# A change to a kernel

A Trainium2 kernel in raw Bass. Each change is traced through the code before it is run; then its result is given, and at the end why.

## The inputs

From the reference program:

~~~python
D_MODEL = 2048
BATCH = 1
SEQ = 256
DEPTH = 1
DA_HEADS = 4
DA_HD = 64
DA_W = DA_HEADS * 2 * DA_HD
SW_HEADS = 8
SW_KV = 2
SW_HD = 64
WINDOW = 128
SW_QW = SW_HEADS * SW_HD
SW_KW = SW_KV * SW_HD
MB_HEADS = 8
MB_HD = 64
MB_W = MB_HEADS * MB_HD
MB_BLOCK = 256
MB_TOPK = 3
MB_CHUNK = 32
Q_BLOCK = 128
N_BUCKETS = 32
MAX_DIST = 128
N_ATT_HEADS = DA_HEADS + SW_HEADS + MB_HEADS
N_BRANCH = 3
IN_W = 3 * DA_W + SW_QW + 2 * SW_KW + 3 * MB_W + N_BRANCH * D_MODEL
D_FF = 5632
CONV_W = 3
EPS = 1e-6
DEPTH_2 = 2
SB_HEADS = 8
SB_HEAD_DIM = 128
SB_WIDTH = SB_HEADS * SB_HEAD_DIM
POOL_WINDOWS = (2, 4, 8, 16)
POOL_GROUPS = len(POOL_WINDOWS)
POOL_WIDTH = D_MODEL - SB_WIDTH
POOL_GROUP_DIM = POOL_WIDTH // POOL_GROUPS
MIX_WIDTH = SB_WIDTH + POOL_WIDTH
EVEN_IN = 4 * SB_WIDTH + 2 * POOL_WIDTH
BLOCK_Q = 128
RWKV_HEAD_DIM = 64
RWKV_HEADS = D_MODEL // RWKV_HEAD_DIM
DECAY_LORA = 96
ICLR_LORA = 96
GN_EPS = 64e-5
L2_EPS = 1e-12
LN_EPS = 1e-5
N_EVEN = (DEPTH_2 + 1) // 2
def setup_inputs(seed=0):
    out = dict(first_inputs(seed))
    for name, value in second_inputs(seed + 1).items():
        if name != "x":
            out[name + "_2"] = value
    return out
def setup_inputs(seed=0):
    import zlib
    import numpy as np
    out = dict(_drawn_inputs(seed))
    spreads = {}
    factors = {'diff_subln_g': 3.129,
     'sinks': 5.254,
     'post_mix_g': 2.949,
     'pre_ffn_g': 3.091,
     'post_ffn_g': 4.315,
     'conv_b': 2.994,
     'od_w1_2': 8.0,
     'od_w2_2': 8.0,
     'od_a0_2': 7.562,
     'od_k_k_2': 23.03,
     'od_k_a_2': 4.981,
     'od_gn_w_2': 6.75,
     'od_gn_b_2': 25.304}
    for name, (base, spread) in spreads.items():
        noise = np.random.default_rng([zlib.crc32(name.encode()), seed]).standard_normal(out[name].shape)
        drawn = base * np.exp(spread * noise) if base else spread * noise
        out[name] = __import__('jax').numpy.asarray(drawn.astype(out[name].dtype))
    for name, factor in factors.items():
        out[name] = (out[name] * factor).astype(out[name].dtype)
    return out
~~~

## The kernel

This version passes the check below. Parts that the changes do not touch are left out, as marked.

~~~python
import math
from contextlib import ExitStack
import numpy as np
import concourse.bass as bass
from concourse import mybir
F32 = mybir.dt.float32
F32R = mybir.dt.float32r
ALU = mybir.AluOpType
ACT = mybir.ActivationFunctionType
AX = mybir.AxisListType
D = 2048
KT = D // 128
S = 256
D_FF = 5632
FT_TILES = D_FF // 128
PANEL = 512
# ... lines 17 to 26 left out
def bucket_rows():
# ... lines 28 to 35 left out
    rows = np.zeros((128, 384), np.float32)
    rows[bucket, i] = 1.0
    rows[:32, dist < 0] = 0.0
    rows[32] = dist < 0
    rows[33] = dist >= 128
    return rows
def constant_tables():
# ... lines 43 to 48 left out
    t = {"ident": eye, "flip": flip, "buckets": bucket_rows(), "marks": marks}
# ... lines 50 to 82 left out
class Job:
    def __init__(self, name, weights, panels, chunks, stationary, looped):
        self.name, self.panels, self.chunks = name, panels, chunks
# ... lines 86 to 88 left out
        self.g0 = self.p0 = 0
    def place(self, g0, p0):
        self.g0, self.p0 = g0, p0
        return g0 + self.panels * self.chunks, p0 + self.panels
def build(nc, a, segments="ABCD"):
# ... lines 94 to 101 left out
    def sem(name):
        if name not in semaphores:
            semaphores[name] = ctx.enter_context(nc.semaphore(name))
        return semaphores[name]
# ... lines 106 to 110 left out
    raw = [at(f"raw{i}", [128, 4, PANEL], F32, 8 * i) for i in range(4)]
    wh = [at(f"w_high{i}", [128, 2, PANEL], F32R, 32 + 4 * i) for i in range(4)]
    wl = [at(f"w_low{i}", [128, 2, PANEL], F32R, 48 + 4 * i) for i in range(4)]
    AHEAD = 3
    X = at("X", [128, 2, D], F32, 64)
    ident = at("ident", [128, 128], F32, 80)
# ... lines 117 to 123 left out
    PS = [ctx.enter_context(nc.psum_tensor(f"bank{i}", [128, 512], F32)) for i in range(8)]
    jobs = []
    plan = {}
    def add_job(name, weights, panels, chunks, stationary, looped):
        j = Job(name, weights, panels, chunks, stationary, looped)
        g, p = (jobs[-1].g0 + jobs[-1].panels * jobs[-1].chunks,
                jobs[-1].p0 + jobs[-1].panels) if jobs else (0, 0)
        j.place(g, p)
        jobs.append(j)
        plan[name] = j
    def kview(w):
        return w.rearrange("(k p) n -> p k n", p=128)
    def chunk_of(g):
        for j in jobs:
            if g < j.g0 + j.panels * j.chunks:
                return j, (g - j.g0) // j.chunks, (g - j.g0) % j.chunks
        return None, 0, 0
    def width_of(g):
        j, p, _ = chunk_of(g)
        return 0 if j is None else j.weights(p)[3]
    def load_weights(sp):
        for j in jobs:
            def one(p, g, c, wait=True, slot=0):
# ... lines 147 to 149 left out
                sp.dma_start(raw[slot][:, :, 0:width],
                             w[:, k0 + 4 * c:k0 + 4 * c + 4, bass.ds(col, width)]
                             ).then_inc(sem(f"raw_loaded{slot}"), 16)
            if not j.looped:
                for p in range(j.panels):
                    for c in range(j.chunks):
# ... lines 156 to 158 left out
                        g = j.g0 + p * j.chunks + c
                        one(p, g, c, g >= 4, g % 4)
            else:
                first = 0
                if j.g0 == 0:
                    for p in range(j.looped):
                        for c in range(j.chunks):
                            g = p * j.chunks + c
                            one((0, p), g, c, g >= 4, g % 4)
                    first = 1
                with sp.Fori(first, j.panels // j.looped) as i:
                    for q in range(j.looped):
                        for c in range(j.chunks):
                            n = q * j.chunks + c
                            one(i * j.looped + q if j.looped == 1 else (i, q),
                                i * (j.looped * j.chunks) + (j.g0 + n), c, True, n % 4)
    def split_high(act, u, n, width, first_uses):
# ... lines 176 to 178 left out
        if not (isinstance(u, int) and u < 4):
            act.wait_ge(sem("w_used"), u - 3)
        act.activation(wh[n % 4][:, :, 0:width], raw_half, ACT.Copy).then_inc(sem("w_high_made"), 1)
# ... lines 182 to 186 left out
    def split_units(eng, high, j, first, count, i=None):
        for m in range(first + AHEAD, first + AHEAD + count):
            n = 2 * j.g0 + m
            if i is None:
                w = width_of(n // 2)
                if not w or n == 2 * plan["odd_out"].g0 + AHEAD:
# ... lines 193 to 197 left out
            else:
                per = j.looped * j.chunks
                last = j.g0 + (j.panels // j.looped - 1) * per + m // 2
                if not width_of(last):
                    raise ValueError("a looped job cannot end the stream")
                if high:
                    split_high(eng, i * (2 * per) + n, n, PANEL, i * (4 * per) + 16 * (n // 8 + 1))
                else:
                    split_low(eng, i * (2 * per) + n, n, PANEL)
    def splits(eng, high, j, g_rel, count, i=None):
        split_units(eng, high, j, 2 * g_rel, 2 * count, i)
    def split_early(eng, high):
        n = 2 * plan["odd_out"].g0 + AHEAD
        if high:
            split_high(eng, n, n, PANEL, 16 * (n // 8 + 1))
        else:
            split_low(eng, n, n, PANEL)
    def splits_begin(eng, high):
        for n in range(AHEAD):
            if high:
# ... lines 218 to 224 stand in the diff
        pe.wait_ge(sem("acc_free"), P + 1)
        for c in range(j.chunks):
            hi, lo, k0 = j.stationary(p_static, c)
            for half in range(2):
                n = (2 * (j.g0 + (p_static if isinstance(p_static, int) else p_static[1]) * j.chunks + c) + half) % 4
                pe.wait_ge(sem("w_low_made"), g * 2 + (2 * c + half + 1))
                for k in (2 * half, 2 * half + 1):
                    if ready is not None:
                        ready(c, k)
                    for t in range(2):
                        xh = hi[:, k0 + k, 128 * t:128 * t + 128]
                        xl = lo[:, k0 + k, 128 * t:128 * t + 128]
                        b = acc[t][:, 0:width]
                        pe.matmul(b, xh, wh[n][:, k % 2, 0:width], start=(c == 0 and k == 0), stop=False)
                        pe.matmul(b, xh, wl[n][:, k % 2, 0:width], start=False, stop=False)
# ... lines 240 to 245 stand in the diff
        if free is not None:
            free()
# ... lines 248 to 258 stand in the diff
        if ready_first is not None:
            ready_first(None, None)
        with pe.Fori(0, j.panels // j.looped) as i:
# ... lines 262 to 268 stand in the diff
                    splits(act, True, j, c, 1)
# ... lines 270 to 276 stand in the diff
        per = j.looped * j.chunks
        with act.Fori(0, j.panels // j.looped) as i:
            for q in range(j.looped):
                splits(act, True, j, q * j.chunks, j.chunks, i)
                evacuate(act, j, (i, q), i * per + (j.g0 + (q + 1) * j.chunks),
                         lambda t: out((i, q), t), None if free is None else lambda: free((i, q)))
                if post:
                    post((i, q))
    def run_vec(vec, j, post=None, each=None):
        if not j.looped:
            for p in range(j.panels):
                for c in range(p * j.chunks, (p + 1) * j.chunks):
                    splits(vec, False, j, c, 1)
                    if each:
                        each(c)
                if post:
                    post(p)
            return
        with vec.Fori(0, j.panels // j.looped) as i:
            for q in range(j.looped):
                splits(vec, False, j, q * j.chunks, j.chunks, i)
                if post:
                    post((i, q))
    def panel_number(j, p):
        return j.p0 + p if isinstance(p, int) else p[0] * j.looped + (j.p0 + p[1])
    def panel_index(j, p):
        return p if isinstance(p, int) else p[0] * j.looped + p[1]
    class Turn:
        count = high = 0
        def __init__(self, tiles, split):
            self.tiles, self.split = tiles, split
            self.first, self.first_high = Turn.count, Turn.high
# ... lines 309 to 311 left out
    def turn_pe(pe, turn, src, ready):
        for n in range(turn.tiles // 2):
            m = turn.first + n
            ready(n)
            if m >= 4:
                pe.wait_ge(sem("turned_read"), m - 3)
            for k in range(2):
                for t in range(2):
                    tr = pe.transpose(PS[4 + m % 4][:, 256 * k + 128 * t:256 * k + 128 * t + 128],
                                      src(2 * n + k, t), ident[:, :])
            tr.then_inc(sem("turned"), 1)
    def turn_high(act, turn, out, scale=None):
        for n in range(turn.tiles // 2):
            m = turn.first + n
            act.wait_ge(sem("turned"), m + 1)
            bank = PS[4 + m % 4]
            if scale is None or scale(2 * n) is None:
                act.activation(out[:, 2 * n:2 * n + 2, :], bank[:, :], ACT.Copy
                               ).then_inc(sem("x_high_made"), 1)
            else:
                act.activation(out[:, 2 * n, :], bank[:, 0:256], ACT.Copy, scale=scale(2 * n))
                act.activation(out[:, 2 * n + 1, :], bank[:, 256:512], ACT.Copy,
                               scale=scale(2 * n + 1)).then_inc(sem("x_high_made"), 1)
    def turn_low(vec, turn, hi, lo, scale=None):
        for n in range(turn.tiles // 2):
            m = turn.first + n
            vec.wait_ge(sem("x_high_made"), turn.first_high + n + 1)
            bank = PS[4 + m % 4]
            if scale is None or scale(2 * n) is None:
                vec.tensor_tensor(lo[:, 2 * n:2 * n + 2, :],
                                  bank[:, :].rearrange("p (k s) -> p k s", k=2),
                                  hi[:, 2 * n:2 * n + 2, :].bitcast(F32), ALU.subtract
                                  ).then_inc(sem("turned_read"), 1)
            else:
# ... lines 346 to 350 left out
                op.then_inc(sem("turned_read"), 1)
    def turned_ready(pe, turn):
        def ready(c, k):
            if c is None:
                pe.wait_ge(sem("turned_read"), turn.first + turn.tiles // 2)
            elif k % 2 == 0:
                pe.wait_ge(sem("turned_read"), turn.first + 2 * c + k // 2 + 1)
        return ready
    class Root:
        count = 0
        def __init__(self, col, width, n, eps):
            self.at = slice(col, col + width)
            self.n, self.eps = n, eps
            self.first = Root.count
# ... lines 365 to 369 left out
    def root_act(act, r):
        act.wait_ge(sem("mean_made"), r.first + 1)
        act.activation(stat[:, r.at], stat[:, r.at], ACT.Sqrt).then_inc(sem("root_made"), 1)
    def root_vec_2(vec, r):
        vec.wait_ge(sem("root_made"), r.first + 1)
        vec.reciprocal(stat[:, r.at], stat[:, r.at]).then_inc(sem("inverse_made"), 1)
        vec.wait_ge(sem("inverse_made"), r.first + 1)
    def square_sums(act, src, cols, junk, ready):
        ready()
# ... lines 379 to 389 left out
    def start_act(act):
        act.dma_start(X[:, :, :], XR).then_inc(sem("x_loaded"), 16)
        act.dma_start(ident[:, :], table("ident")).then_inc(sem("start_loaded"), 16)
        for n, (name, rows) in enumerate((("pre_mix_g", 16), ("pre_ffn_g", 16))):
# ... lines 394 to 402 left out
    def start_pe(pe):
        pe.wait_ge(sem("start_loaded"), 16 * 8)
        pe.transpose(PS[4][:, 0:128], vec_in[:, :], ident[:, :])
        for i in range(4):
            tr = pe.transpose(PS[5][:, 88 * i:88 * i + 88], conv_in[:, i, :], ident[0:88, 0:88])
        tr.then_inc(sem("gains_turned"), 1)
        pe.wait_ge(sem("gains_ready"), 1)
    def start_vec(vec):
        vec.memset(small[:, :], 0.0).then_inc(sem("acc_free"), 2)
# ... lines 412 to 421 left out
    PR = [at(f"a_probs{i}", [128, 384], F32, PH + 92 + 1.5 * i) for i in range(2)]
# ... lines 423 to 436 left out
    BR = [at(f"a_branch{i}", [128, 2, PANEL], F32, PH + 104 + 4 * i) for i in range(2)]
    BG = [at(f"a_gate_bias{i}", [128, PANEL], F32, PH + 112 + 2 * i) for i in range(2)]
# ... lines 439 to 446 left out
    if "A" in segments:
        w_in_v = kview(a["w_in"][0])
        add_job("qkv", lambda p: (w_in_v, 0, PANEL * p, PANEL if p < 7 else 256), 8, 4,
                lambda p, c: (xh, xl, 4 * c), 0)
        add_job("gates", lambda p: (w_in_v, 0, ((p if isinstance(p, int) else p[0] * 2 + p[1]) * PANEL) + GATES, PANEL),
                12, 4, lambda p, c: (xh, xl, 4 * c), 2)
        w_branch = [kview(a[n][0]) for n in ("w_oa", "w_ob", "w_oc")]
        add_job("branches", lambda p: (w_branch[p % 3], 0, PANEL * (p // 3), PANEL), 12, 1,
                lambda p, c: (yh, yl, 4 * (p % 3)), 0)
        w_out_v = kview(a["w_out"][0])
        add_job("mix_out", lambda p: (w_out_v, 0, PANEL * p, PANEL), 4, 4,
# ... lines 458 to 472 left out
    def a_pool(gp):
# ... lines 474 to 484 left out
        for h in range(20):
            if h >= 4:
                gp.wait_ge(sem("scores"), last_use[h - 4] + 1)
            for q, (c, w) in enumerate(((0, 128), (128, 256))):
                src = bass.AP(tensor=bias_rows.tensor, offset=384 * h + 128 * (1 - q), ap=[[1, 128], [1, w]])
# ... lines 490 to 492 left out
        for p in range(12):
            if p >= 2:
                gp.wait_ge(sem("gate_biased"), p - 1)
            gp.dma_start(BG[p % 2][:, :], a["b_gate"][0, PANEL * p:PANEL * p + PANEL].partition_broadcast(128)
# ... lines 497 to 504 left out
    def a_pe(pe):
        turn_pe(pe, TA_h, lambda k, t: XN[:, t, 128 * k:128 * k + 128], lambda n: pe.wait_ge(sem("x_normed"), 1))
# ... lines 507 to 509 left out
        run_pe(pe, plan["qkv"], turned_ready(pe, TA_h))
        jq = plan["qkv"]
        def ft_ready(n):
            pe.wait_ge(sem("acc_free"), jq.p0 + jq.panels + 2)
            if n == 6:
                pe.wait_ge(sem("k_swapped"), 1)
        turn_pe(pe, TA_f, ft_source, ft_ready)
        for i in range(len(U) + 2):
            if i < len(U):
# ... lines 519 to 521 left out
                if i == 0:
                    pe.wait_ge(sem("turned_read"), TA_f.first + 11)
# ... lines 524 to 531 left out
            if 1 <= i <= len(U):
# ... lines 533 to 536 left out
                for b in range(3):
                    tr = pe.transpose(PS[6 + n % 2][:, 128 * b:128 * b + 128], PR[n % 2][:, 128 * b:128 * b + 128],
                                      ident[:, :])
                tr.then_inc(sem("probs_transposed"), 1)
# ... lines 541 to 554 left out
        turn_pe(pe, TA_y, lambda k, t: PJ[:, t, (128 * k if k < 8 else 512 + 128 * k):(128 * k if k < 8 else 512 + 128 * k) + 128],
                y_ready)
        run_pe(pe, plan["gates"])
        run_pe(pe, plan["branches"], lambda c, k: pe.wait_ge(sem("turned_read"), TA_y.first + 6) if k == 0 else None)
        turn_pe(pe, TA_m, lambda k, t: MX[:, t, 128 * k:128 * k + 128],
                lambda n: pe.wait_ge(sem("mix_made"), 3 * (n // 2 + 1)))
        run_pe(pe, plan["mix_out"], turned_ready(pe, TA_m))
    def a_act(act):
# ... lines 563 to 568 left out
        run_act(act, plan["qkv"], lambda p, t: PJ[:, t, PANEL * p:PANEL * p + (PANEL if p < 7 else 256)])
        for i in range(len(U) + 1):
# ... lines 571 to 584 left out
            if i >= 1:
# ... lines 586 to 589 left out
                act.activation(PT[n % 2][:, :], PS[6 + n % 2][:, 0:384], ACT.Copy).then_inc(sem("probs_turned"), 1)
# ... lines 591 to 599 left out
        run_act(act, plan["gates"], lambda p, t: GA[:, t, bass.ds((p[0] * 2 + p[1]) * PANEL, PANEL)])
        jb = plan["branches"]
        def gate(p):
            n, b = p // 3, p % 3
            col = b * D + n * PANEL
            act.wait_ge(sem("gate_biased"), 12)
            act.activation(GA[:, :, col:col + PANEL], GA[:, :, col:col + PANEL], ACT.Sigmoid)
            if p >= 2:
                act.wait_ge(sem("mix_made"), p - 1)
        run_act(act, jb, lambda p, t: BR[p % 2][:, t, :], free=gate)
        turn_high(act, TA_m, mh)
        run_act(act, plan["mix_out"], lambda p, t: YA[:, t, PANEL * p:PANEL * p + PANEL])
        square_sums(act, lambda t: YA[:, t, :], 10, JK,
                    lambda: act.wait_ge(sem("acc_free"), plan["mix_out"].p0 + 4 + 2))
# ... lines 614 to 619 left out
    def a_vec(vec):
# ... lines 621 to 636 left out
        vec.scalar_tensor_tensor(out=small[:, 37:38], in0=small[:, 35:36], scalar=-0.2, in1=small[:, 34:35],
                                 op0=ALU.add, op1=ALU.subtract).then_inc(sem("a_vec"), 1)
        vec.wait_ge(sem("a_vec"), 2)
        run_vec(vec, plan["qkv"])
        jq = plan["qkv"]
        vec.wait_ge(sem("acc_free"), jq.p0 + jq.panels + 2)
        vec.tensor_copy(KS[:, :, 0:64], PJ[:, :, 2112:2176])
        vec.tensor_copy(KS[:, :, 64:128], PJ[:, :, 2048:2112]).then_inc(sem("k_swapped"), 1)
        for n in range(11):
            vec.wait_ge(sem("turned"), TA_f.first + n + 1)
            q = n in (0, 1, 4, 5, 7, 8)
            m = TA_f.first + n
            vec.tensor_scalar(FT[:, 2 * n:2 * n + 2, :], PS[4 + m % 4][:, :].rearrange("p (k s) -> p k s", k=2),
                              0.125 if q else 1.0, None, ALU.mult).then_inc(sem("turned_read"), 1)
# ... lines 651 to 700 left out
        def bias(p):
            P = panel_number(jg, p)
            vec.wait_ge(sem("acc_free"), P + 3)
            i, q = p
            vec.wait_ge(sem(f"gate_bias_loaded{q}"), i * 16 + 16)
            g = GA[:, :, bass.ds((i * 2 + q) * PANEL, PANEL)]
            vec.tensor_tensor(g, g, BG[q][:, :].unsqueeze(1).to_broadcast([128, 2, PANEL]), ALU.add
                              ).then_inc(sem("gate_biased"), 1)
        run_vec(vec, jg, bias)
        jb = plan["branches"]
        def mix(p):
            n, b = p // 3, p % 3
            vec.wait_ge(sem("acc_free"), jb.p0 + p + 3)
            g = GA[:, :, b * D + n * PANEL:b * D + n * PANEL + PANEL]
            m = MX[:, :, n * PANEL:n * PANEL + PANEL]
# ... lines 716 to 722 left out
        run_vec(vec, jb, mix)
        turn_low(vec, TA_m, mh, ml)
        run_vec(vec, plan["mix_out"])
# ... lines 726 to 746 left out
    UP = [at(f"b_up{q}", [128, 2, PANEL], F32, 64 + 4 * q) for q in range(2)]
# ... lines 748 to 753 left out
    if "B" in segments:
        w_up_v, w_down_v = kview(a["w_up"][0]), kview(a["w_down"][0])
        add_job("up", lambda p: (w_up_v, 0, p[0] * PANEL + D_FF * p[1] if not isinstance(p, int) else 0, PANEL),
                22, 4, lambda p, c: (bh, bl, 4 * c), 2)
        add_job("down", lambda p: (w_down_v, 0, PANEL * p, PANEL), 4, 11, lambda p, c: (fh, fl, 4 * c), 0)
# ... lines 759 to 768 left out
    def b_pe(pe):
        turn_pe(pe, TB_h, lambda k, t: BN[:, t, 128 * k:128 * k + 128], lambda n: pe.wait_ge(sem("b_normed"), 1))
        j = plan["up"]
        turned_ready(pe, TB_h)(None, None)
        def turn_up(i, q, first=False):
            pe.wait_ge(sem("acc_free"), i * 2 + (j.p0 + q + 3))
            for b in range(2):
                if not first:
                    pe.wait_ge(sem("convolved"), i * 4 + (2 * q + b - 3))
                bank = PS[4 + 2 * q + b]
                for k in range(2):
                    for t in range(2):
                        f = 2 * b + k
                        tr = pe.transpose(bank[:, 256 * k + 128 * t:256 * k + 128 * t + 128],
                                          UP[q][:, t, 128 * f:128 * f + 128], ident[:, :])
                tr.then_inc(sem("up_turned"), 1)
        def products(i, q):
            panel_products(pe, j, (i, q), i * 8 + (j.g0 + q * 4), i * 2 + (j.p0 + q))
# ... lines 787 to 799 left out
        run_pe(pe, plan["down"], lambda c, k: pe.wait_ge(sem("ff_low_made"), c + 1) if k == 0 else None)
    def b_act(act):
# ... lines 802 to 807 left out
        def panel(i, q, free):
            splits(act, True, j, q * 4, 4, i) if not isinstance(i, int) else splits(act, True, j, i * 8 + q * 4, 4)
            if free:
                act.wait_ge(sem("up_turned"), i * 4 + (2 * q - 2))
            evacuate(act, j, (i, q), i * 8 + (j.g0 + 4 * q + 4), lambda t: UP[q][:, t, :])
# ... lines 813 to 824 left out
        def high(i):
            act.wait_ge(sem("ff_made"), i + 1)
            act.activation(fh[:, bass.ds(i * 4, 4), :], CV[1][:, :, :], ACT.Copy).then_inc(sem("ff_high_made"), 1)
        def gate_tap(i, free):
            if free:
                act.wait_ge(sem("ff_made"), i)
            last_tap(i, 0)
        def value_tap(i, free):
            if free:
# ... lines 834 to 855 left out
        run_act(act, jd, lambda p, t: YB[:, t, PANEL * p:PANEL * p + PANEL])
        square_sums(act, lambda t: YB[:, t, :], 14, JB2, lambda: act.wait_ge(sem("acc_free"), jd.p0 + 4 + 2))
        root_act(act, RT_f)
    JB2 = at("b_squares_out", [128, 1, D], F32, PH + 24)
    def b_vec(vec):
# ... lines 861 to 868 left out
        def panel(i, q, first=0, count=4):
            at = q * 4 + first
            splits(vec, False, j, at, count, i) if not isinstance(i, int) else splits(vec, False, j, i * 8 + at, count)
        def taps(i, q, free):
            if free:
                vec.wait_ge(sem("last_tap"), i * 4 + (2 * q - 2))
            src = conv[:, :, bass.ds(i * 4 + 44 * q, 4)]
            vec.tensor_copy(CW[:, q, :, :], src).then_inc(sem("taps_ready"), 1)
            vec.wait_ge(sem("taps_ready"), i * 2 + (q + 1))
        def older_taps(i, q, between=None):
            for b in range(2):
                if b and between:
                    between()
# ... lines 882 to 897 left out
        def low(i):
            vec.wait_ge(sem("ff_high_made"), i + 1)
            vec.tensor_tensor(fl[:, bass.ds(i * 4, 4), :], CV[1][:, :, :], fh[:, bass.ds(i * 4, 4), :].bitcast(F32),
                              ALU.subtract).then_inc(sem("ff_low_made"), 1)
        def gate(i, free, between=None):
            taps(i, 0, free)
            older_taps(i, 0, between)
        def value(i, free, between=None):
            taps(i, 1, free)
            older_taps(i, 1, between)
# ... lines 908 to 927 left out
        run_vec(vec, plan["down"])
# ... lines 929 to 935 left out
    ch = at("c_x_high", [128, KT, S], F32R, PH)
    cl = at("c_x_low", [128, KT, S], F32R, PH + 16)
    PC = at("c_proj", [128, 2, 6144], F32, PH + 32)
# ... lines 939 to 945 left out
    m_ones = at("c_minus_ones", [128, 128], F32, PH + 115.5)
    before = at("c_before", [128, 128], F32, PH + 116)
    hidden = at("c_hidden", [128, 128], F32, PH + 116.5)
    PL = at("c_pooled", [128, 8, S], F32, PH + 80)
    WP = at("c_pool_weights", [128, 2, 4, 256], F32, PH + 88)
    YC = at("c_out", [128, 2, D], F32, PH + 80)
# ... lines 952 to 959 stand in the diff
    def diagonal(x):
        return x[:, :].rearrange("p (b s) -> p b s", b=3)[:, 0:3:2, :]
    def c_ready(e):
        if "B" in segments:
            e.wait_ge(sem("ffn_added"), 4)
        else:
            e.wait_ge(sem("x_loaded"), 16)
    def c_pool(gp):
        c_ready(gp)
        for g in range(4):
            gp.dma_start(pools[:, g, 0:256], table(f"pool{g}a")).then_inc(sem("c_loaded"), 16)
            gp.dma_start(pools[:, g, 256:384], table(f"pool{g}b")).then_inc(sem("c_loaded"), 16)
        gp.dma_start(prow[:, :], a["ev_pool_scale_2"][0].partition_broadcast(128)).then_inc(sem("c_loaded"), 16)
        gp.dma_start(suffix[:, :], table("suffix")).then_inc(sem("c_loaded"), 16)
        gp.dma_start(m_ones[:, :], table("minus_ones")).then_inc(sem("c_loaded"), 16)
        gp.dma_start(before[:, :], table("before")).then_inc(sem("c_loaded"), 16)
        gp.dma_start(hidden[:, :], table("hidden")).then_inc(sem("c_loaded"), 16)
        gp.wait_ge(sem("stick_values"), 8)
        for g in range(4):
            gp.dma_start(WP[:, :, g, :], a["ev_w_pool_2"][0, g].rearrange("(k p) n -> p k n", p=128)
                         ).then_inc(sem("pool_weights_loaded"), 16)
# ... lines 981 to 995 stand in the diff
                if i >= 2:
                    pe.wait_ge(sem("stick_exp"), i - 1)
                pe.matmul(bank[:, 0:256], FC[:, 8 + h, 0:128], FC[:, h, :], start=True, stop=True)
                pe.matmul(bank[:, 256:384], FC[:, 8 + h, 128:256], FC[:, h, 128:256], start=False, stop=True,
                          skip_group_check=True).then_inc(sem("stick_scores"), 1)
            if 1 <= i <= 8:
# ... lines 1002 to 1005 left out
                pe.matmul(diagonal(bank[:, 0:384]), ident[:, :], hidden[:, :].unsqueeze(1).to_broadcast([128, 2, 128]),
# ... lines 1007 to 1009 left out
            if i >= 2:
                n = i - 2
                bank, w = PS[6 + n % 2], WT[n % 2]
                pe.wait_ge(sem("stick_exp"), n + 1)
                if n >= 2:
                    pe.wait_ge(sem("mixed_made"), n - 1)
                v = [PC[:, t, 2048 + 128 * n:2048 + 128 * n + 128] for t in range(2)]
                pe.matmul(bank[:, 0:128], w[:, 0:128], v[0], start=True, stop=True)
# ... lines 1018 to 1025 stand in the diff
                          start=(k == 0), stop=True, skip_group_check=True)
# ... lines 1027 to 1054 stand in the diff
                if i >= 2:
                    act.wait_ge(sem("softplus_made"), i - 1)
                act.activation(t[:, :], PS[4 + i % 2][:, 0:384], ACT.Abs).then_inc(sem("softplus_parts"), 1)
                act.wait_ge(sem("softplus_parts"), 3 * i + 1)
                act.activation(t[:, :], t[:, :], ACT.Exp, scale=-1.0).then_inc(sem("softplus_parts"), 1)
                act.wait_ge(sem("softplus_parts"), 3 * i + 2)
                act.activation(t[:, :], t[:, :], ACT.Ln, bias=1.0).then_inc(sem("softplus_parts"), 1)
            if i >= 1:
                n = i - 1
                act.wait_ge(sem("stick_logs"), n + 1)
# ... lines 1065 to 1085 stand in the diff
                if i >= 2:
                    vec.wait_ge(sem("stick_logs"), i - 1)
                vec.scalar_tensor_tensor(out=sp[:, :], in0=PS[4 + i % 2][:, 0:384], scalar=0.0, in1=TC[i % 2][:, :],
                                         op0=ALU.max, op1=ALU.add).then_inc(sem("softplus_made"), 1)
                vec.wait_ge(sem("softplus_made"), i + 1)
                vec.tensor_tensor(diagonal(sp), diagonal(sp), mask, ALU.mult).then_inc(sem("softplus_masked"), 1)
# ... lines 1092 to 1111 stand in the diff
    NORMS = {}
    def norm_act(act, n):
        n = n if "C" in segments else 0
        act.wait_ge(sem("variance_ready"), n + 1)
        act.activation(nstat[:, 94:96], nstat[:, 94:96], ACT.Sqrt).then_inc(sem("deviation_made"), 1)
    def norm_vec(vec, y, rows, loaded, job, done, n):
# ... lines 1118 to 1124 left out
        vec.wait_ge(sem("acc_free"), job.p0 + job.panels + 2)
# ... lines 1126 to 1128 left out
        for t in range(2):
            behind(1) if t == 0 else behind(0)
            for c in range(4):
                op = vec.bn_stats(small[:, 24 * t + 6 * c:24 * t + 6 * c + 6], X[:, t, PANEL * c:PANEL * c + PANEL])
# ... lines 1133 to 1147 left out
        for i, f in enumerate((ALU.mult, ALU.add)):
            for t in range(2):
                behind(1 if i == 0 or t == 0 else 0)
                op = vec.tensor_tensor(X[:, t, :], X[:, t, :], rows[:, i, :], f)
# ... lines 1152 to 1162 left out
    DS = [at(f"d_staged{i}", [128, 2, PANEL], F32, PH + 112 + 4 * i) for i in range(2)]
    LW = [at(f"d_lora_in{i}", [128, KT, LORA], F32, PH + 80 + 6 * i) for i in range(2)]
    TH = at("d_lora", [LORA, 2, S], F32, 84)
    GW = 256
# ... lines 1167 to 1179 left out
    tk, tw, ta, tq, tr, te, tn, tb = [at(f"d_t{i}", [128, 2, GW], F32, PH + 74 + 2 * i) for i in range(8)]
# ... lines 1181 to 1202 left out
    both = d_tables[:, 7 * 64:9 * 64]
# ... lines 1204 to 1215 left out
    if "D" in segments:
        for n, (name, w) in enumerate((("r", "od_w_r_2"), ("k", "od_w_k_2"), ("v", "od_w_v_2"), ("g", "od_w_g_2"))):
            wv = kview(a[w][0])
            add_job("odd_" + name, (lambda wv: lambda p: (wv, 0, PANEL * p, PANEL))(wv), 4, 4,
                    (lambda n: lambda p, c: (dh[n % 2], dl[n % 2], 4 * c))(n), 0)
        w_oo = kview(a["od_w_o_2"][0])
        add_job("odd_out", lambda p: (w_oo, 0, PANEL * p, PANEL), 4, 4, lambda p, c: (oh, ol, 4 * c), 0)
# ... lines 1223 to 1254 left out
    def group_loads(sp):
        for par in range(2):
            sp.wait_ge(sem(f"rkvg_stored{par}"), 16 * 8)
        sp.wait_ge(sem("w_low_made"), 2 * (plan["odd_out"].g0 + 2))
# ... lines 1259 to 1285 left out
    def prep_pe(pe, n, part):
# ... lines 1287 to 1305 left out
        if part in (5, 6):
# ... lines 1307 to 1310 left out
            for j in (0, 1) if part == 5 else (2, 3):
                if j >= 2:
                    await_step(pe, "prep_act", f"turned{j - 2}", n)
                t, p = j // 2, j % 2
                for q, src in enumerate((AQ[par], tr, NEG_B[par], KH[par])):
                    tr_ = pe.transpose(PS[6 + j % 2][:, 128 * q:128 * q + 128], src[:, t, 128 * p:128 * p + 128],
                                       ident[:, :])
                tr_.then_inc(sem("prep_pe"), 1)
    def prep_act(act, n, part):
# ... lines 1320 to 1332 left out
        if part == 3:
            await_step(act, "prep_pe", "sums", n)
            cs = PS[6][:, :].rearrange("p (t n) -> p t n", t=2)
            act.activation(tr[:, :, :], cs, ACT.Exp, scale=-C)
# ... lines 1337 to 1340 left out
        if part in (5, 6):
            if part == 5 and n >= 2:
                await_step(act, "state_vec", "rx2", n - 2)
            for j in (0, 1) if part == 5 else (2, 3):
                await_step(act, "prep_pe", f"turn{j}", n)
                inc(act.activation(FR[par][:, j, :], PS[6 + j % 2][:, :], ACT.Copy))
    def prep_pool(gp, n, part):
# ... lines 1348 to 1355 left out
        if part == 3:
# ... lines 1357 to 1359 left out
            inc(gp.tensor_tensor(tr[:, :, :], r[:, :, :], tr[:, :, :], ALU.mult))
# ... lines 1361 to 1455 left out
    def level_act(act, n, k, stage):
        if stage == "T":
            for t in range(2):
                await_step(act, "level_pe", f"{k}T{t}", n)
                act.activation(XT[n % 2][t][:, :, :], level_bank(t), ACT.Copy).then_inc(sem("level_act"), 1)
# ... lines 1461 to 1580 left out
    def state_act(act, n, step):
        for name, bank, out in (("r0", 2, R0), ("w", 3, WW), ("xq", 2, XQ), ("o0", 3, O0)):
            if step == name:
                await_step(act, "state_pe", name, n)
                act.activation(out[:, :, :], PS[bank][:, :].rearrange("p (t n) -> p t n", t=2), ACT.Copy
                               ).then_inc(sem("state_act"), 1)
    def state_vec(vec, n, step):
# ... lines 1588 to 1616 left out
        if step == "ru":
# ... lines 1618 to 1621 left out
            for q in range(2):
                o = OO[:, :, :].rearrange("p t (k h e) -> p t k h e", k=2, h=2)[:, :, :, q, :]
                first = O0[:, :, :].rearrange("p t (k h e) -> p t k h e", k=2, h=2)[:, :, :, q, :]
                inc(vec.tensor_tensor(o, first, PS[4 + q][:, 0:256].rearrange("p (t k e) -> p t k e", t=2, k=2),
# ... lines 1626 to 1630 left out
    def pipeline(eng, level, state, prep, post, score):
# ... lines 1632 to 1636 left out
        for n in range(GROUPS + 1):
            for half in range(1, 11):
# ... lines 1639 to 1645 left out
                if n >= 1 and half in POST_AT:
                    post(eng, n - 1, POST_AT[half])
# ... lines 1648 to 1705 left out
    def d_pool(gp):
# ... lines 1707 to 1711 left out
        for k, name in enumerate(GEMMS):
            j = plan["odd_" + name]
            for p in range(4):
                gp.wait_ge(sem("acc_free"), j.p0 + p + 3)
                gp.dma_start(kept[k].rearrange("(t p) d -> p t d", p=128)[:, :, PANEL * p:PANEL * p + PANEL],
# ... lines 1717 to 1719 left out
        first = tables["level0"][0]
        gp.dma_start(d_tables[:, :], a["tables"][:, first:first + D_TABLES]).then_inc(sem("d_loaded"), 16)
# ... lines 1722 to 1725 left out
        for rows, n in ((STEPS_I, 40), (FIRST_I, 8)):
            gp.tensor_copy(rows[:, :, :, :].rearrange("p a h s -> p (a h) s"),
                           ident_b.unsqueeze(1).to_broadcast([128, n, 64])).then_inc(sem("identities_made"), 1)
        pipeline(gp, idle, idle, prep_pool, post_pool, idle)
        gp.wait_ge(sem("turned"), TD_o.first + 8)
# ... lines 1731 to 1734 left out
    def d_pe(pe):
        turn_pe(pe, TD_x, lambda k, t: X[:, t, 128 * k:128 * k + 128], lambda n: d_ready(pe))
# ... lines 1737 to 1742 left out
        for n, name in enumerate(GEMMS):
            run_pe(pe, plan["odd_" + name], (lambda n: lambda c, k: pe.wait_ge(sem("mix_low_made"), 4 * n + c + 1)
# ... lines 1745 to 1749 left out
        turn_pe(pe, TD_o, lambda k, t: OT[:, t, 128 * k:128 * k + 128],
                lambda n: await_step(pe, "post_pool", "out", n))
        run_pe(pe, plan["odd_out"], turned_ready(pe, TD_o))
    def d_act(act):
        def high(n, i):
            k = slice(4 * i, 4 * i + 4)
            act.wait_ge(sem("mixed"), 4 * (0, 3, 4, 5)[n] + i + 1)
            act.activation(dh[n % 2][:, k, :], MT[:, k, :], ACT.Copy).then_inc(sem("mix_high_made"), 1)
        for n in range(8):
            m = TD_x.first + n
            act.wait_ge(sem("turned"), m + 1)
            act.activation(xT[:, 2 * n:2 * n + 2, :], PS[4 + m % 4][:, :].rearrange("p (k s) -> p k s", k=2), ACT.Copy
                           ).then_inc(sem("turned_read"), 1)
# ... lines 1763 to 1766 left out
        def free(p):
            if stores[0] >= 2:
                act.wait_ge(sem(f"rkvg_stored{p % 2}"), 16 * (stores[0] // 2))
            stores[0] += 1
        def lora(i):
            act.wait_ge(sem("lora_products"), i + 1)
            act.activation(TH[:, i, :], PS[4 + i][0:LORA, 0:S], ACT.Tanh if i == 0 else ACT.Copy
                           ).then_inc(sem("lora_hidden"), 1)
        for n, name in enumerate(GEMMS):
            def post(p, n=n):
                if n == 0 and p in (1, 2):
                    lora(p - 1)
            def each(c, n=n):
                first = 12 if n == 0 else 5
# ... lines 1781 to 1787 stand in the diff
        run_act(act, plan["odd_out"], lambda p, t: YD[:, t, PANEL * p:PANEL * p + PANEL])
        norm_act(act, 1)
    def d_vec(vec):
        def shift(i):
            k = slice(4 * i, 4 * i + 4)
            vec.wait_ge(sem("turned_read"), TD_x.first + 2 * i + 2)
# ... lines 1794 to 1817 left out
        for n, name in enumerate(GEMMS):
            def each(c, n=n):
                if n == 0:
                    if c < 12:
                        mixed("wak"[c // 4], c % 4)
                    else:
                        low(1, c - 12)
                elif n < 3 and c < 4:
                    mixed(GEMMS[n + 1], c)
                elif n < 3 and 5 <= c < 9:
                    low(n + 1, c - 5)
            run_vec(vec, plan["odd_" + name], None, each)
# ... lines 1830 to 1832 left out
        run_vec(vec, plan["odd_out"])
# ... lines 1834 to 1872 left out
def kernel(**inputs):
# ... lines 1874 to 1883 left out
    args["tables"] = nc.dram_tensor("in_tables", tables.shape, F32, kind="ExternalInput").ap()
# ... lines 1885 to 1888 left out
~~~

## The check

Each version is built for the chip and then run in the instruction-level simulator with its race detector on. The run must end, and the outputs must be finite and agree with the reference within bounds. A version can fail by a data race, a semaphore race, a deadlock, NaN or inf, wrong values, a read of memory that it has not written, or a refusal by the build. The simulator fills memory that was never written with NaN and refuses most reads of bytes that still belong to an earlier tile.

## Change 1, to the kernel above

~~~diff
--- before.py
+++ after.py
@@ -218,7 +218,7 @@
                 split_high(eng, n, n, width_of(n // 2), 16)
             else:
                 split_low(eng, n, n, width_of(n // 2))
-    def panel_products(pe, j, p_static, g, P, ready=None):
+    def panel_products(pe, j, p_static, g, P, ready=None, each=None):
         width = j.weights(p_static)[3]
         par = (j.p0 + (p_static if isinstance(p_static, int) else p_static[1])) % 2
         acc = [PS[2 * par + t] for t in range(2)]
@@ -240,6 +240,8 @@
                         mm = pe.matmul(b, xl, wh[n][:, k % 2, 0:width], start=False,
                                        stop=(c == j.chunks - 1 and k == 3))
                 mm.then_inc(sem("w_used"), 1)
+            if each is not None:
+                each(c)
     def evacuate(act, j, p_static, g_end, out, free=None, f=ACT.Copy):
         width = j.weights(p_static)[3]
         par = (j.p0 + (p_static if isinstance(p_static, int) else p_static[1])) % 2
@@ -248,11 +250,12 @@
         act.wait_ge(sem("w_used"), g_end * 2)
         act.activation(out(0), PS[2 * par][:, 0:width], f)
         act.activation(out(1), PS[2 * par + 1][:, 0:width], f).then_inc(sem("acc_free"), 1)
-    def run_pe(pe, j, ready_first=None, between=None):
+    def run_pe(pe, j, ready_first=None, between=None, each=None):
         if not j.looped:
             for p in range(j.panels):
                 r = ready_first if p == 0 else None
-                panel_products(pe, j, p, j.g0 + p * j.chunks, j.p0 + p, r)
+                panel_products(pe, j, p, j.g0 + p * j.chunks, j.p0 + p, r,
+                               None if each is None else (lambda p: lambda c: each(p * j.chunks + c))(p))
                 if between:
                     between(p)
             return
@@ -262,7 +265,7 @@
             for q in range(j.looped):
                 panel_products(pe, j, (i, q), i * (j.looped * j.chunks) + (j.g0 + q * j.chunks),
                                i * j.looped + (j.p0 + q))
-    def run_act(act, j, out, free=None, post=None, each=None, f=ACT.Copy):
+    def run_act(act, j, out, free=None, post=None, each=None, f=lambda p: ACT.Copy):
         if not j.looped:
             for p in range(j.panels):
                 for c in range(p * j.chunks, (p + 1) * j.chunks):
@@ -270,7 +273,7 @@
                     if each:
                         each(c)
                 evacuate(act, j, p, j.g0 + (p + 1) * j.chunks, lambda t: out(p, t),
-                         None if free is None else lambda: free(p), f)
+                         None if free is None else lambda: free(p), f(p))
                 if post:
                     post(p)
             return
@@ -952,8 +955,9 @@
     LN = at("c_norm_rows", [128, 2, D], F32, PH + 96)
     if "C" in segments:
         w_ev = kview(a["ev_w_in_2"][0])
-        add_job("even_in", lambda p: (w_ev, 0, (p if isinstance(p, int) else p[0] * 2 + p[1]) * PANEL, PANEL),
-                12, 4, lambda p, c: (ch, cl, 4 * c), 2)
+        add_job("even_qkv", lambda p: (w_ev, 0, (p if isinstance(p, int) else p[0] * 2 + p[1]) * PANEL, PANEL),
+                6, 4, lambda p, c: (ch, cl, 4 * c), 2)
+        add_job("even_rest", lambda p: (w_ev, 0, (6 + p) * PANEL, PANEL), 6, 4, lambda p, c: (ch, cl, 4 * c), 0)
         w_eo = kview(a["ev_w_out_2"][0])
         add_job("even_out", lambda p: (w_eo, 0, PANEL * p, PANEL), 4, 4, lambda p, c: (ch, cl, 4 * c), 0)
         TC_x, TC_f, TC_m = Turn(16, True), Turn(16, False), Turn(16, True)
@@ -981,15 +985,24 @@
         gp.wait_ge(sem("mixed_made"), 12)
         for i, n in enumerate(("ln_g_2", "ln_b_2")):
             gp.dma_start(LN[:, i, :], a[n][0].partition_broadcast(128)).then_inc(sem("c_norm_loaded"), 16)
+    STICK_AT, POOL_AT = 4, 16
     def c_pe(pe):
         turn_pe(pe, TC_x, lambda k, t: X[:, t, 128 * k:128 * k + 128], lambda n: c_ready(pe))
-        run_pe(pe, plan["even_in"], turned_ready(pe, TC_x))
-        j = plan["even_in"]
-        turn_pe(pe, TC_f, lambda k, t: PC[:, t, 128 * k:128 * k + 128],
-                lambda n: pe.wait_ge(sem("acc_free"), j.p0 + j.panels + 2))
-        pe.wait_ge(sem("turned_read"), TC_f.first + 8)
-        pe.wait_ge(sem("c_loaded"), 16 * 13)
-        for i in range(8 + 2):
+        run_pe(pe, plan["even_qkv"], turned_ready(pe, TC_x))
+        def rows(n):
+            if n == 0:
+                pe.wait_ge(sem("acc_free"), plan["even_qkv"].p0 + 6 + 2)
+            m = TC_f.first + n
+            pe.wait_ge(sem("turned_read"), m - 3)
+            for k in (2 * n, 2 * n + 1):
+                for t in range(2):
+                    tr = pe.transpose(PS[4 + m % 4][:, 256 * (k % 2) + 128 * t:256 * (k % 2) + 128 * t + 128],
+                                      PC[:, t, 128 * k:128 * k + 128], ident[:, :])
+            tr.then_inc(sem("turned"), 1)
+        def stick(i):
+            if i == 0:
+                pe.wait_ge(sem("turned_read"), TC_f.first + 8)
+                pe.wait_ge(sem("c_loaded"), 16 * 13)
             if i < 8:
                 h = i
                 bank = PS[4 + i % 2]
@@ -1018,8 +1031,11 @@
                 pe.matmul(bank[:, 128:256], w[:, 128:256], v[0], start=True, stop=False)
                 pe.matmul(bank[:, 128:256], w[:, 256:384], v[1], start=False, stop=True
                           ).then_inc(sem("stick_values"), 1)
-        for g in range(4):
-            bank = PS[g]
+        def pool_sums(g):
+            bank = PS[4 + g]
+            if g == 0:
+                pe.wait_ge(sem("acc_free"), plan["even_rest"].p0 + 4 + 2)
+                pe.wait_ge(sem("mixed_made"), 8)
             for k in range(2):
                 c = 4096 + 256 * g + 128 * k
                 pe.matmul(bank[:, 256 * k:256 * k + 256], PC[:, 0, c:c + 128], pools[:, g, 0:256],
@@ -1027,28 +1043,35 @@
                 mm = pe.matmul(bank[:, 256 * k + 128:256 * k + 256], PC[:, 1, c:c + 128], pools[:, g, 256:384],
                                start=False, stop=True, skip_group_check=True)
             mm.then_inc(sem("pool_sums"), 1)
-        pe.wait_ge(sem("pool_weights_loaded"), 64)
-        for g in range(4):
+        def pool_products(g):
             bank = PS[4 + g]
+            if g == 0:
+                pe.wait_ge(sem("pool_weights_loaded"), 64)
             pe.wait_ge(sem("pooled"), g + 1)
-            if g == 0:
-                pe.wait_ge(sem("mixed_made"), 8)
-                pe.wait_ge(sem("stick_exp"), 8)
             for t in range(2):
                 for k in range(2):
                     mm = pe.matmul(bank[:, 256 * t:256 * t + 256], PL[:, 2 * g + k, 128 * t:128 * t + 128],
                                    WP[:, k, g, :], start=(k == 0), stop=(k == 1))
             mm.then_inc(sem("pool_products"), 1)
-        turn_pe(pe, TC_m, lambda k, t: PC[:, t, 128 * k:128 * k + 128], lambda n: pe.wait_ge(sem("mixed_made"), 12))
+        def each(c):
+            if c < STICK_AT:
+                rows(2 * c)
+                rows(2 * c + 1)
+            if STICK_AT <= c < STICK_AT + 10:
+                stick(c - STICK_AT)
+            if POOL_AT <= c < POOL_AT + 4:
+                pool_sums(c - POOL_AT)
+            if POOL_AT + 2 <= c < POOL_AT + 6:
+                pool_products(c - POOL_AT - 2)
+        run_pe(pe, plan["even_rest"], each=each)
+        pe.wait_ge(sem("pool_scaled"), 4)
+        turn_pe(pe, TC_m, lambda k, t: PC[:, t, 128 * k:128 * k + 128],
+                lambda n: pe.wait_ge(sem("mixed_made"), 8 if n < 4 else 5 + n))
         run_pe(pe, plan["even_out"], turned_ready(pe, TC_m))
     def c_act(act):
         turn_high(act, TC_x, ch)
-        j = plan["even_in"]
-        run_act(act, j, lambda p, t: PC[:, t, bass.ds((p[0] * 2 + p[1]) * PANEL, PANEL)])
-        act.wait_ge(sem("acc_free"), j.p0 + j.panels + 2)
-        act.activation(PC[:, :, 3072:4096], PC[:, :, 3072:4096], ACT.Silu)
-        act.activation(PC[:, :, 5120:6144], PC[:, :, 5120:6144], ACT.Silu).then_inc(sem("silu_made"), 1)
-        for i in range(8 + 1):
+        run_act(act, plan["even_qkv"], lambda p, t: PC[:, t, bass.ds((p[0] * 2 + p[1]) * PANEL, PANEL)])
+        def stick(i):
             if i < 8:
                 t = TC[i % 2]
                 act.wait_ge(sem("stick_scores"), i + 1)
@@ -1065,21 +1088,27 @@
                 if n >= 2:
                     act.wait_ge(sem("stick_values"), n - 1)
                 act.activation(WT[n % 2][:, :], PS[4 + n % 2][:, 0:384], ACT.Exp).then_inc(sem("stick_exp"), 1)
+        def each(c):
+            if STICK_AT < c <= STICK_AT + 9:
+                stick(c - STICK_AT - 1)
+        run_act(act, plan["even_rest"], lambda p, t: PC[:, t, (6 + p) * PANEL:(7 + p) * PANEL], None, None, each,
+                lambda p: ACT.Copy if p in (2, 3) else ACT.Silu)
         turn_high(act, TC_m, ch)
         run_act(act, plan["even_out"], lambda p, t: YC[:, t, PANEL * p:PANEL * p + PANEL])
         norm_act(act, 0)
     def c_vec(vec):
         turn_low(vec, TC_x, ch, cl)
-        run_vec(vec, plan["even_in"])
-        for n in range(8):
+        run_vec(vec, plan["even_qkv"])
+        freed = plan["even_rest"].p0 + 2
+        def rows(n):
             m = TC_f.first + n
             vec.wait_ge(sem("turned"), m + 1)
             vec.tensor_scalar(FC[:, 2 * n:2 * n + 2, :], PS[4 + m % 4][:, :].rearrange("p (k s) -> p k s", k=2),
                               128 ** -0.5 if n < 4 else 1.0, None, ALU.mult).then_inc(sem("turned_read"), 1)
-        vec.wait_ge(sem("silu_made"), 1)
-        vec.wait_ge(sem("c_loaded"), 16 * 13)
         mask = before[:, :].unsqueeze(1).to_broadcast([128, 2, 128])
-        for i in range(8 + 2):
+        def stick(i):
+            if i == 0:
+                vec.wait_ge(sem("c_loaded"), 16 * 13)
             if i < 8:
                 sp = SP[i % 2]
                 vec.wait_ge(sem("softplus_parts"), 3 * i + 3)
@@ -1092,20 +1121,40 @@
             if i >= 2:
                 n = i - 2
                 vec.wait_ge(sem("stick_values"), n + 1)
+                vec.wait_ge(sem("acc_free"), freed + 1 + n // 4)
                 vec.tensor_tensor(PC[:, :, 128 * n:128 * n + 128], PS[6 + n % 2][:, 0:256].rearrange("p (t e) -> p t e", t=2),
                                   PC[:, :, 3072 + 128 * n:3072 + 128 * n + 128], ALU.mult).then_inc(sem("mixed_made"), 1)
-        for g in range(4):
+        def pooled(g):
             vec.wait_ge(sem("pool_sums"), g + 1)
-            vec.tensor_copy(PL[:, 2 * g:2 * g + 2, :], PS[g][:, :].rearrange("p (k s) -> p k s", k=2)
+            vec.tensor_copy(PL[:, 2 * g:2 * g + 2, :], PS[4 + g][:, :].rearrange("p (k s) -> p k s", k=2)
                             ).then_inc(sem("pooled"), 1)
-        for g in range(4):
+        def pool_out(g):
+            return PC[:, :, 1024 + 256 * g:1024 + 256 * g + 256]
+        def scaled(g):
             vec.wait_ge(sem("pool_products"), g + 1)
-            m = PC[:, :, 1024 + 256 * g:1024 + 256 * g + 256]
-            vec.tensor_tensor(m, PS[4 + g][:, :].rearrange("p (t n) -> p t n", t=2),
+            vec.tensor_tensor(pool_out(g), PS[4 + g][:, :].rearrange("p (t n) -> p t n", t=2),
                               prow[:, 256 * g:256 * g + 256].unsqueeze(1).to_broadcast([128, 2, 256]), ALU.mult
                               ).then_inc(sem("pool_scaled"), 1)
+        def gated(g):
             vec.wait_ge(sem("pool_scaled"), g + 1)
-            vec.tensor_tensor(m, m, PC[:, :, 5120 + 256 * g:5120 + 256 * g + 256], ALU.mult).then_inc(sem("mixed_made"), 1)
+            vec.wait_ge(sem("acc_free"), freed + 5 + g // 2)
+            vec.tensor_tensor(pool_out(g), pool_out(g), PC[:, :, 5120 + 256 * g:5120 + 256 * g + 256], ALU.mult
+                              ).then_inc(sem("mixed_made"), 1)
+        def each(c):
+            if 1 <= c <= 4:
+                rows(2 * c - 2)
+                rows(2 * c - 1)
+            if STICK_AT < c <= STICK_AT + 10:
+                stick(c - STICK_AT - 1)
+            if POOL_AT < c <= POOL_AT + 4:
+                pooled(c - POOL_AT - 1)
+            if POOL_AT + 2 < c <= POOL_AT + 6:
+                scaled(c - POOL_AT - 3)
+            if POOL_AT + 5 < c <= POOL_AT + 7:
+                gated(c - POOL_AT - 6)
+        run_vec(vec, plan["even_rest"], None, each)
+        gated(2)
+        gated(3)
         turn_low(vec, TC_m, ch, cl)
         run_vec(vec, plan["even_out"])
         norm_vec(vec, YC, LN, "c_norm_loaded", plan["even_out"], "even_normed", 0)
@@ -1781,7 +1830,7 @@
                 if n < 3 and first <= c < first + 4:
                     high(n + 1, c - first)
             run_act(act, plan["odd_" + name], lambda p, t: DS[p % 2][:, t, :], free, post, each,
-                    ACT.Silu if name == "g" else ACT.Copy)
+                    lambda p, name=name: ACT.Silu if name == "g" else ACT.Copy)
         split_early(act, True)
         pipeline(act, level_act, state_act, prep_act, post_act, idle)
         turn_high(act, TD_o, oh)
~~~

### Trace

1. Hunks in order.
 - `panel_products` and `run_pe` gain `each`, called after each chunk's two `w_used` increments.
 - `run_act` takes `f` as a function of the panel.
 - Job `even_in` (12 panels, looped by 2) becomes `even_qkv` (6, looped) plus `even_rest` (6, unrolled).
 - `c_pe`: row transposes, stick steps and pool products become callbacks at chunks 0-3, 4-13, 16-19 and 18-21. Pool sums move from `PS[g]` to `PS[4 + g]`. The TC_m waits change.
 - `c_act`: `silu_made` goes and Silu is applied in evacuation; `stick` runs at chunks 5-13.
 - `c_vec`: the same work is interleaved, with `acc_free` waits in place of `silu_made`.
 - The odd jobs pass a lambda for `f`.

2. Signatures. `evacuate(..., f(p))` receives ACT.Copy or ACT.Silu. The default lambda returns Copy. The looped branch and the direct call in `b_act` still use `evacuate`'s own default. In the odd call, `lambda p, name=name` binds the name. The positional `None, None, each, lambda` in `c_act` matches free, post, each, f. The binding is sound.

3. Job numbering. Could the split shift slots or banks? `even_qkv` has 24 chunks and 6 panels, so `even_rest` starts at g0+24, p0+6, and both slot (mod 4) and panel parity are kept. The looped split's lookahead reaches three units into the next job, where `width_of` is 512, so the PANEL constant is right. The raw count grows by `4 * per` = 32 each trip: 8 chunks over 4 slots, two loads of 16 each. Columns are (6+p)·512: 3072 for p=0 up to 5632 for p=5. Consistent.

4. Rows. PE after chunk 0 waits `acc_free` ≥ p0+6+2; with the initial 2, that means all six qkv panels are in PC. `rows(n)` waits `turned_read` ≥ m-3 and writes `PS[4 + m % 4]`. At chunk 2, rows(4) needs rows(0) read, which Vector does at chunk 1. At chunk 3, rows(6) needs rows(2), read by Vector at chunk 2. Rows 6 and 7 are read at Vector chunk 4. Order holds.

5. Could the interleaving deadlock? Vector and Scalar at chunk c make units 2c+3 and 2c+4; the printed high wait `w_used ≥ u - 3` needs 2c+1, the first half of PE chunk c. The low split's waits are left out. PE chunk c needs units 2c, 2c+1, produced in the others' chunk c-1 splits, after their callbacks of c-2.
 - Of PE's callbacks, Vector `each(c)` and Scalar `each(c)` wait only on those up to c-1: Vector rows(0) at 1 on PE 0; Scalar stick(0) at 5 on PE stick(0) at 4.
 - PE `each(c)` waits on Vector and Scalar callbacks of c: PE stick(0) at 4 needs rows 7 at Vector 4, whose splits need only PE chunk 4's first half.
 No cycle appears for the first trips.

6. Middle trip, PE stick(5) at chunk 9. `stick_exp ≥ 4` comes from Scalar stick(4) at its chunk 9, which waits `stick_scores ≥ 5` and `stick_logs ≥ 4`, both issued by PE at chunk 8. The softplus step for head 4 runs in Vector stick(4) at chunk 9, fed by `softplus_parts ≥ 15` from that same Scalar callback. For the values, n=3 needs `mixed_made ≥ 2`: Vector mixes head 1 in stick(3), chunk 8. Scalar's panel evacuation after chunk 7 waits for PE chunk 7's matmuls, which precede PE's callback 7, so it cannot wait on that callback. Last trip: PE stick(9) at 13 needs `stick_exp ≥ 8`, from Scalar stick(8) at 13; Vector stick(9) at 14 closes `mixed_made` at 8.

7. Without `silu_made`, may Vector read gates before Silu? Mix n reads columns 3072+128n and waits `freed + 1 + n // 4`, with freed = p0+2. For n=0..3 that is p0+3, panel 0 (3072-3583). For n=4..7 it is p0+4, panel 1 (3584-4095). Silu is chosen for panels 0, 1, 4, 5; Copy for 2, 3 (4096-5119), the pool inputs, as the removed code had it. The increment rides the second evacuation, and the Trainium skill describes the Scalar queue as strict FIFO, the first half being issued ahead. Gated g waits freed+5+g//2: p0+7 for g=0,1 (panel 4, 5120-5631), p0+8 for g=2,3 (panel 5). All match.

8. Pool banks. `pool_sums(0)` at chunk 16 waits p0+6, so panels 0-3 are evacuated, and `mixed_made ≥ 8`. Are banks 4 and 5 still being read? Scalar's last Exp reads bank 5; PE already waited `stick_exp ≥ 8` in stick(9). Banks 6 and 7 are covered by `mixed_made`. Accumulators use banks 0-3 only, so `start` on bank 4+g clears no open accumulator: the PSUM page of the Trainium skill limits the clearing to the one bank and its quadrants. This is also why moving off `PS[g]` is needed with even_rest live.

9. Products. `pool_products(g)` overwrites bank 4+g after `pooled ≥ g+1`, the copy out of that bank, at Vector chunk 17+g; PE runs it at 18+g. Its callback precedes or follows sums of other banks: at 18, sums(2) on bank 6 and products(0) on bank 4. `scaled(g)` runs at Vector 19..22, with PE products at 18..21. `gated` runs at 22 and 23 for g=0,1, then 2 and 3 after `run_vec`. gated(2) needs panel 5's evacuation, which waits only for PE chunk 23 and Scalar's own splits. That closes.

10. Turn TC_m. PE waits `pool_scaled ≥ 4`, so every product bank is read before transposes reuse 4-7. n<4 covers columns 0-1023 and needs 8; n=4 covers 1024-1279 and needs 9, gated(0); n=7 needs 12. Scalar rewrites `ch` only after `turned` for TC_m, which PE issues behind all even_rest matmuls.

11. SBUF overlays. PL (PH+80..88) and WP (PH+88..96) share offsets with regions whose declarations are partly left out. PL is written after `pool_sums`, behind all stick matmuls on PE; WP loads still wait `stick_values ≥ 8`. LN still waits `mixed_made ≥ 12`, Vector's last step, after every pool read. Mixes overwrite q columns 0-1023, and scaled writes k columns 1024-2047, both after `turned_read` shows the transposes finished. V columns 2048-3071 are never overwritten. YC over PL and WP follows even_out matmuls, later than the pool products.

12. Removed waits. PE's `c_loaded` wait moves into stick(0); Vector's too, ahead of `mask` and `prow`. Operands keep their earlier engines; PC, FC and PL are written by the same engines as before.

13. Weighing. No printed line leaves an access unordered or a wait unreachable. The riskiest new access is pool sums entering banks 4-7 during even_rest, closed by `mixed_made ≥ 8` together with stick(9)'s `stick_exp ≥ 8`. The forecast is that the version passes; omitted allocation lines are the residual risk.

Verdict before the run: it passes the check (chance of passing: 86 in 100).

### Result

The version passed the check. It also gave the right result on a Trainium2 chip.

## Why change 1 passed

A near version failed with a data race:

~~~text
PsumBankConflict: PSUM bank conflict (core 0): PE WRITE(bank7) and the earlier DVE READ(bank7) both use PSUM bank 7, partitions 0-31, and nothing orders them: the earlier instruction is DVE instruction #1111 and engine PE is only synchronized with DVE instructions through #1109.
Prior Instruction I-17031 : DVE TensorTensor wait:S[pool_products]>=4 out=[dt.float32@c_proj_121_set+1792:[[12288, 128], [6144, 2], [1, 256]]] in=[dt.float32@bank7_set:[[512, 128], [1, 512]], dt.float32@c_pool_scale_130_set+768:[[1024, 128], [0, 2], [1, 256]]] op=AluOpType.mult  update:S[pool_scaled]++1
[cut]
~~~

From that version to this one:

~~~diff
--- before.py
+++ after.py
@@ -1065,4 +1065,5 @@
                 pool_products(c - POOL_AT - 2)
         run_pe(pe, plan["even_rest"], each=each)
+        pe.wait_ge(sem("pool_scaled"), 4)
         turn_pe(pe, TC_m, lambda k, t: PC[:, t, 128 * k:128 * k + 128],
                 lambda n: pe.wait_ge(sem("mixed_made"), 8 if n < 4 else 5 + n))
~~~

The tightest place is the handover of banks 4 to 7 from the pool products to the TC_m transposes. `scaled(g)` on Vector reads `PS[4 + g]` and increments `pool_scaled`; `turn_pe` then writes `PS[4 + m % 4]` on PE. The new TC_m waits, `8 if n < 4 else 5 + n`, ask of the first four steps of `turn_pe` only that the eight stick mixes be done, and those say nothing of `scaled`. The line `pe.wait_ge(sem("pool_scaled"), 4)` closes the gap: it stands after `run_pe(pe, plan["even_rest"], each=each)` and before `turn_pe`, so all four banks have been read.

The near version lacks only that line. Its message names a PE write to bank7 against DVE instruction #1111, a `TensorTensor` that waits `pool_products` >= 4, reads bank7 and increments `pool_scaled`: that is `scaled(3)`. PE was synchronized only through #1109. The old code waited `mixed_made` 12 for every transpose, which follows every `scaled`, so it needed no such line.

The rule is in the PSUM skill page: two engines on one bank and quadrant must be ordered, since the hardware does not arbitrate. The message applies it as "nothing orders them".

The trace in hindsight. Step 10 decided it: "PE waits `pool_scaled ≥ 4`, so every product bank is read before transposes reuse 4-7", the very line the near version lacks. Step 13 ranked pool sums entering banks 4-7 as the riskiest access instead; that place is closed by the waits it names, but the near run shows the exit from those banks was the tight one.

Two statements are false. Step 11: "LN still waits `mixed_made ≥ 12`, Vector's last step"; after `gated(3)` Vector still runs `turn_low`, `run_vec` and `norm_vec`. Step 5: "produced in the others' chunk c-1 splits" holds for unit 2c+1 only; chunk c makes units 2c+3 and 2c+4, so unit 2c comes from the chunk c-2 splits. This is harmless, since the unit is ready earlier than the step assumes.

Steps 5 and 11 rested partly on left-out lines, the low split's waits and the overlays; the pass settles both for the simulator and the chip run.

To carry over. When a change relaxes a wait that guards the start of PE transposes into PSUM banks, check that PE still waits for every earlier Vector read of those same banks, not only for the source data.
